# A change to a kernel

A Trainium2 kernel in raw Bass. Each change is traced through the code before it is run; then its result is given, and at the end why.

## The inputs

From the reference program:

~~~python
D_MODEL = 2048
BATCH = 1
SEQ = 256
DEPTH = 1
N_HEADS = 16
N_KV_HEADS = 4
HEAD_DIM = D_MODEL // N_HEADS
GROUP = N_HEADS // N_KV_HEADS
Q_BLOCK = 128
ROPE_THETA = 10000.0
AXIS_DIM = HEAD_DIM // 2
GRID_W = 64
CONV_WIDTH = D_MODEL // 2
CONV_KERNEL = 31
D_FF = 4 * D_MODEL
PLE_DIM = 256
N_BRANCHES = 2
EPS = 1e-6
Q_W = N_HEADS * HEAD_DIM
KV_W = N_KV_HEADS * HEAD_DIM
IN_W = 2 * CONV_WIDTH + Q_W + 2 * KV_W + N_BRANCHES * D_MODEL
kernel_name = "hybrid_conformer_gqa_axial_gated_encoder_block"
_drawn_inputs = setup_inputs
def setup_inputs(seed: int = 0) -> dict:
    key = jax.random.key(seed)
    ks = jax.random.split(key, 24)
    f32 = jnp.float32
    def nrm(k, shape, scale):
        return jax.random.normal(k, shape, f32) * scale
    def gain(k, shape):
        return 1.0 + 0.02 * jax.random.normal(k, shape, f32)
    return {
        "x": nrm(ks[0], (BATCH, SEQ, D_MODEL), 1.0),
        "p": nrm(ks[1], (DEPTH, BATCH, SEQ, PLE_DIM), 1.0),
        "norm_mix": gain(ks[2], (DEPTH, D_MODEL)),
        "w_in": nrm(ks[3], (DEPTH, D_MODEL, IN_W), D_MODEL ** -0.5),
        "w_dw": nrm(ks[4], (DEPTH, CONV_KERNEL, CONV_WIDTH), CONV_KERNEL ** -0.5),
        "conv_ln_g": gain(ks[5], (DEPTH, CONV_WIDTH)),
        "conv_ln_b": nrm(ks[6], (DEPTH, CONV_WIDTH), 0.02),
        "w_conv_proj": nrm(ks[7], (DEPTH, CONV_WIDTH, D_MODEL), CONV_WIDTH ** -0.5),
        "q_norm": gain(ks[8], (DEPTH, HEAD_DIM)),
        "k_norm": gain(ks[9], (DEPTH, HEAD_DIM)),
        "w_attn_proj": nrm(ks[10], (DEPTH, Q_W, D_MODEL), Q_W ** -0.5),
        "w_out": nrm(ks[11], (DEPTH, D_MODEL, D_MODEL), D_MODEL ** -0.5),
        "norm_ffn": gain(ks[12], (DEPTH, D_MODEL)),
        "w_ff1": nrm(ks[13], (DEPTH, D_MODEL, D_FF), D_MODEL ** -0.5),
        "w_ff2": nrm(ks[14], (DEPTH, D_FF, D_MODEL), D_FF ** -0.5),
        "norm_ple": gain(ks[15], (DEPTH, D_MODEL)),
        "w_ple_gate": nrm(ks[16], (DEPTH, D_MODEL, D_MODEL), D_MODEL ** -0.5),
        "w_ple_proj": nrm(ks[17], (DEPTH, PLE_DIM, D_MODEL), PLE_DIM ** -0.5),
        "norm_final": gain(ks[18], (D_MODEL,)),
    }
def setup_inputs(seed=0):
    import zlib
    import numpy as np
    out = dict(_drawn_inputs(seed))
    spreads = {}
    factors = {'norm_mix': 7.076,
     'conv_ln_g': 28.752,
     'conv_ln_b': 29.118,
     'q_norm': 8.0,
     'k_norm': 8.0,
     'norm_ffn': 9.369,
     'norm_ple': 200.0,
     'norm_final': 22.427,
     'p': 8.0,
     'w_ple_gate': 8.0,
     'w_ple_proj': 8.0}
    for name, (base, spread) in spreads.items():
        noise = np.random.default_rng([zlib.crc32(name.encode()), seed]).standard_normal(out[name].shape)
        drawn = base * np.exp(spread * noise) if base else spread * noise
        out[name] = __import__('jax').numpy.asarray(drawn.astype(out[name].dtype))
    for name, factor in factors.items():
        out[name] = (out[name] * factor).astype(out[name].dtype)
    return out
~~~

## The kernel

This version passes the check below. Parts that the changes do not touch are left out, as marked.

~~~python
import concourse.bass as bass
from concourse import mybir
from contextlib import ExitStack
P = 128
T = 256
TT = T // P
D = 2048
KT = D // P
COLS = 512
NB = D // COLS
HD = 128
KVH = 4
GROUP = COLS // HD
CW = D // 2
CT_TILES = CW // P
# ... lines 16 to 20 left out
CHUNK_KT = 2
CHUNK = CHUNK_KT * COLS
LAG = RING - 1
IN_A, IN_B, IN_Q, IN_K, IN_V, IN_GC, IN_GA = 0, 2, 4, 8, 9, 10, 14
JOBS = [("b", 0, 0), ("a", 0, 0), ("b", 1, 0), ("a", 1, 0), ("k", 0, 0), ("v", 0, 0)]
# ... lines 26 to 28 left out
JOBS += [("attn_proj", n, 0) for n in range(NB)]
# ... lines 30 to 35 left out
def rows_of(kind):
    return {"conv_proj": CW, "ple_proj": PLE}.get(kind, D)
def chunks_of(kind):
    return rows_of(kind) // (CHUNK_KT * P)
# ... lines 40 to 42 left out
FIRST = {}
for number, job in enumerate(JOBS):
    FIRST.setdefault(job[0], number)
LOOP_JOBS = 2 * NB
LOOP_FIRST = FIRST["ff1"] + 1
LOOP_COUNT = FF_QUARTERS - 1
# ... lines 49 to 55 stand in the diff
def squared_sums(j):
    kind, _, quarter = JOBS[j]
    return kind in ("out", "ple_gate") or (kind == "ff2" and quarter == FF_QUARTERS - 1)
STEPS = [[] for _ in range(START[-1] + 2 * LAG)]
for j, (kind, _, _) in enumerate(JOBS):
    end = START[j + 1] - 1
    if kind in ("k", "q"):
        for at, step in ((0, "squares0"), (1, "squares1"), (2, "drain"), (3, "rotate0"), (4, "rotate1"), (6, "rotate2"),
                         (8, "turn")):
            STEPS[end + at].append((step, j))
        continue
    STEPS[end].append(("drain", j))
    if squared_sums(j):
        STEPS[end + 1].append(("row_squares", j))
    if turned(j):
        STEPS[end + 3].append(("turn", j))
STEPS[START[0] + 4].append(("rms", 0))
# ... lines 73 to 79 stand in the diff
    STEPS[NORM_START + at].append((step, 0))
STEPS[START[FIRST["out"] + 1] + 5].append(("turn_p", 0))
TURN, SPLIT = {}, {}
for steps in STEPS:
# ... lines 84 to 92 stand in the diff
       "ln_g": (3 * KT, CT_TILES), "ln_b": (3 * KT + CT_TILES, CT_TILES)}
VECS = 3 * KT + 2 * CT_TILES
TAP_ORDER = [TAPS // 2] + [k for k in range(TAPS) if k != TAPS // 2]
TAP_RUN = 4
TAP_COUNT = TAPS * CT_TILES
TAP_START = START[2] + 6
TAPS_AT = [range(0)] * START[-1]
for c in range(TAP_START, START[-1]):
    done = TAPS_AT[c - 1].stop
    busy = any(step[0] in ("rotate0", "rotate1", "rotate2", "scores", "values") for step in STEPS[c - LAG])
    TAPS_AT[c] = range(done, min(done + (1 if busy else 3 if c % 3 == 0 else 2), TAP_COUNT))
X_SQUARES = [TT * NB + which * TT * NB + (TT * GROUP * (1 + KVH) if which else 0) for which in range(4)]
def after(value, per_round, i):
    return value if i is None else value + i * per_round
def program(nc, x, p, norm_mix, w_in, w_dw, conv_ln_g, conv_ln_b, w_conv_proj, q_norm, k_norm,
# ... lines 108 to 111 left out
    weights = {"attn_proj": w_attn_proj, "conv_proj": w_conv_proj, "out": w_out,
               "ple_proj": w_ple_proj, "ple_gate": w_ple_gate}
    in_job = {"a": IN_A, "b": IN_B, "q": IN_Q, "k": IN_K, "v": IN_V, "gate_conv": IN_GC, "gate_attn": IN_GA}
    top = [nc.sbuf_base + 31 & ~31]
    def place(name, shape, dt=f32, at=None):
        size = 2 if dt == bf16 else 4
        for s in shape[1:]:
            size *= s
        offset = top[0] if at is None else at
        if at is None:
# ... lines 122 to 128 stand in the diff
    gate_c = place("gate_c", [P, TT, D])
    gate_a = place("gate_a", [P, TT, D])
    taps_nat = place("taps_nat", [TAPS, CW], at=gates_at)
    vec_nat = place("vec_nat", [VECS, P], at=gates_at + 4 * CW)
    relu = place("relu", [P, TT, COLS], at=gates_at)
    squared = place("squared", [P, TT, COLS], at=gates_at + 4 * TT * COLS)
    ple_out = place("ple_out", [P, NB, TT, COLS], at=gates_at)
# ... lines 136 to 153 stand in the diff
    conv_at = top[0]
    glu_t = place("glu_t", [P, CT_TILES, T])
    conv = place("conv", [P, CT_TILES, T])
    p_nat = place("p_nat", [P, TT, PLE], at=conv_at + 4 * T)
    ln_factor = place("ln_factor", [P, T], at=conv_at)
    cos_nat = place("cos_nat", [P, TT, HD], at=conv_at + 4 * CT_TILES * T)
    sin_nat = place("sin_nat", [P, TT, HD], at=conv_at + 4 * (CT_TILES * T + T))
    gain_nat = place("gain_nat", [P, 2, HD], at=conv_at + 4 * (CT_TILES * T + 2 * T))
# ... lines 162 to 165 left out
    k_tables_at = gates_at + 4 * TT * D
    rope_c = place("rope_cq", [P, TT, HD]), place("rope_ck", [P, TT, HD], at=k_tables_at)
    rope_s = place("rope_sq", [P, TT, HD]), place("rope_sk", [P, TT, HD], at=k_tables_at + 4 * T)
    junk = place("junk", [P, 2, COLS], bf16)
    sum_sq = place("sum_sq", [P, 4, TT, NB])
    mean_sq = place("mean_sq", [P, 4, TT])
    rstd = place("rstd", [P, 4, TT])
    head_sq = place("head_sq", [P, TT * GROUP])
    head_ms = place("head_ms", [P, TT * GROUP])
    minus_half = place("minus_half", [P, TT * GROUP])
    head_factor = place("head_factor", [P, TT * GROUP])
    head_rstd = place("head_rstd", [P, TT * GROUP])
    top_score = place("top_score", [P, GROUP])
    exp_bias = place("exp_bias", [P, GROUP])
    exp_sum = place("exp_sum", [P, GROUP])
    exp_rec = place("exp_rec", [P, GROUP])
    ctx = ExitStack()
    with ctx:
        def sem(name):
            return ctx.enter_context(nc.semaphore(name))
        sums = ctx.enter_context(nc.psum_tensor("sums", [P, 2, TT, COLS], f32))
        turn_ps = ctx.enter_context(nc.psum_tensor("turn_ps", [P, NB * T], f32))
        score_ps = ctx.enter_context(nc.psum_tensor("score_ps", [P, GROUP * T], f32))
# ... lines 189 to 199 left out
        x_turned = sem("x_turned")
        x_high = sem("x_high")
        x_low = sem("x_low")
        tables_ready = sem("tables_ready")
        high_ready = sem("high_ready")
        low_ready = sem("low_ready")
# ... lines 206 to 211 stand in the diff
        turn_done = sem("turn_done")
        turn_high = sem("turn_high")
        turn_moved = sem("turn_moved")
        squares_done = sem("squares_done")
        mean_ready = sem("mean_ready")
        head_mean = sem("head_mean")
# ... lines 218 to 243 left out
        def wait_drained(eng, j, i=None):
            eng.wait_ge(drained[j % 2], after(j // 2 + 1, LOOP_JOBS // 2, i))
# ... lines 246 to 248 left out
        def _(sp):
            x_v = x[0].rearrange("(t p) n -> p t n", p=P)
            def load_x(n):
                cols = slice(n * COLS, (n + 1) * COLS)
                sp.dma_start(x_nat[:, :, cols], x_v[:, :, cols]).then_inc(x_loaded[n], 16)
            def load_tables():
# ... lines 255 to 262 left out
                sp.dma_start(gain_nat[:, 0, :], q_norm.broadcast_to([P, HD])).then_inc(rope_loaded, 16)
                sp.dma_start(gain_nat[:, 1, :], k_norm.broadcast_to([P, HD])).then_inc(rope_loaded, 16)
# ... lines 265 to 282 left out
            sp.dma_start(vec_nat[0:KT, :], norm_mix[0].rearrange("(r n) -> r n", n=P)).then_inc(mix_loaded, 16)
            load_x(0)
            for j in range(LOOP_FIRST):
# ... lines 286 to 291 left out
                if j == FIRST["attn_proj"]:
                    sp.wait_ge(turn_moved, TURN["values", UNITS - 1] + 1)
                    sp.dma_start(x_nat[:, :, :], x_v).then_inc(again_loaded, 16)
# ... lines 295 to 297 left out
                if j == FIRST["ff1"]:
                    wait_drained(sp, FIRST["out"] - 1)
# ... lines 300 to 309 left out
            for t in range(TT):
                for n, ready, count in ((0, out_high, 1), (2, out_low, 1), (1, out_high, 2), (3, out_low, 2)):
                    cols = slice(n * COLS, (n + 1) * COLS)
                    sp.wait_ge(ready, t * 2 + count)
                    sp.dma_start(out_v[:, t, cols], x_nat[:, t, cols]).then_inc(out_stored, 16)
            sp.wait_ge(out_stored, 16 * NB * TT)
        @block.gpsimd
        def _(pool):
# ... lines 318 to 324 left out
            def rms(which, toks=slice(0, TT)):
                means[0] += 1
                pool.wait_ge(mean_ready, means[0])
                pool.tensor_tensor(rstd[:, which, toks], mean_sq[:, which, toks], minus_half[:, toks], ALU.pow)\
# ... lines 329 to 331 left out
            for n in range(1 + KVH):
                pool.wait_ge(squares_done, X_SQUARES[0] + TT * GROUP * (n + 1))
                pool.tensor_scalar(head_ms[:, :], head_sq[:, :], 1.0 / HD, EPS, ALU.mult, ALU.add).then_inc(head_mean, 1)
# ... lines 335 to 338 left out
                pool.tensor_tensor(head_factor[:, :].rearrange("p (t h) -> p t h", t=TT),
                                   head_rstd[:, :].rearrange("p (t h) -> p t h", t=TT),
                                   rstd[:, 0, :].unsqueeze(2).to_broadcast([P, TT, GROUP]), ALU.mult)\
                    .then_inc(factor_ready, 1)
            rms(1)
            rms(2)
            for t in range(TT):
# ... lines 346 to 356 stand in the diff
                    pe.wait_ge(turn_moved, after(TURN[step], NB, i))
            def turn(j, i=None):
                kind, n, _ = JOBS[j]
                cols = slice(n * COLS, (n + 1) * COLS)
                begin_turn(("turn", j), i)
                if kind in ("k", "q"):
                    pe.wait_ge(q_ready, j - FIRST["k"] + 1 - (kind == "q"))
                else:
                    wait_drained(pe, j, i)
                src = {"a": glu[:, :, :], "k": q_nat[:, :, :], "q": q_nat[:, :, :], "conv_proj": gate_c[:, :, cols],
                       "out": x_nat[:, :, cols], "ff1": squared[:, :, :], "ff2": x_nat[:, :, cols]}[kind]
                transposes(turn_ps, src).then_inc(turn_done, 1)
            def scores(u):
                g, t = divmod(u, TT)
# ... lines 371 to 379 stand in the diff
                pe.wait_ge(probs_ready, u + 1)
                for h in range(GROUP):
                    for s in range(TT):
                        last = pe.transpose(turn_ps[:, s * COLS + h * P:s * COLS + (h + 1) * P],
                                            probs[:, h, s * P:(s + 1) * P], ident[:, :])
                last.then_inc(turn_done, 1)
# ... lines 386 to 394 stand in the diff
                pe.wait_ge(exp_ready, UNITS)
                pe.matmul(score_ps[:, which * COLS:which * COLS + T], mean_w[:, :], chan_sum[:, :],
                          start=True, stop=True).then_inc(stat_done, 1)
            def turn_p():
                begin_turn(("turn_p", 0))
                pe.wait_ge(p_loaded, 16)
                for kt in range(PLE // P):
                    for t in range(TT):
                        last = pe.transpose(turn_ps[:, kt * T + t * P:kt * T + (t + 1) * P],
                                            p_nat[:, t, kt * P:(kt + 1) * P], ident[:, :])
# ... lines 405 to 415 stand in the diff
                    source = ("turn_p", 0)
                if b == 0 and n % 2 == 0 and (kind in ("out", "ff2", "ple_gate") or (kind == "ff1" and quarter == 0)):
                    before = {"out": FIRST["conv_proj"], "ff1": FIRST["out"], "ff2": j - NB,
                              "ple_gate": FIRST["ple_proj"] - NB}[kind]
                    source = ("turn", before + n // 2)
                if source:
                    pe.wait_ge(turn_moved, after(TURN[source] + 1, NB, i))
            def products(j, i=None):
                kind, _, _ = JOBS[j]
                hi, lo = {"attn_proj": (b_hi, b_lo), "conv_proj": (c_hi, c_lo), "ff1": (b_hi, b_lo),
                          "ple_proj": (c_hi, c_lo), "ple_gate": (b_hi, b_lo)}.get(kind, (a_hi, a_lo))
# ... lines 427 to 431 left out
                def three_passes(n, tiles):
                    slot = (START[j] + n) % RING
                    for r in range(CHUNK_KT):
                        kt = n * CHUNK_KT + r
                        cols = slice(r * COLS, (r + 1) * COLS)
                        for t in tiles:
                            toks = slice(t * P, (t + 1) * P)
                            dst = sums[:, j % 2, t, :]
                            first, final = kt == 0, kt == count * CHUNK_KT - 1
                            pe.matmul(dst, hi[:, kt, toks], w_hi[:, slot, cols], start=first, stop=False)
                            pe.matmul(dst, hi[:, kt, toks], w_lo[:, slot, cols], start=False, stop=False)
                            last = pe.matmul(dst, lo[:, kt, toks], w_hi[:, slot, cols], start=False, stop=final)
                    return last
                by_chunk = count - RING if j == len(JOBS) - 1 else count
                for n in range(by_chunk):
# ... lines 447 to 454 left out
                    for what, m in STEPS[c]:
                        if what == "turn":
                            turn(m, i)
                        if what == "scores":
                            scores(m)
                        if what == "probs":
                            turn_probs(m)
                        if what == "values":
                            values(m)
# ... lines 464 to 467 left out
                        if what == "turn_p":
                            turn_p()
                for t in range(TT if by_chunk < count else 0):
                    for n in range(by_chunk, count):
                        if t == 0:
                            pe.wait_ge(low_ready, START[j] + n + 1)
                        last = three_passes(n, [t])
                    last.then_inc(tile_done, 1)
# ... lines 476 to 483 stand in the diff
                for ct in range(CT_TILES):
                    last = pe.transpose(sums[:, 1, 1, ct * 32:ct * 32 + TAPS], taps_nat[:, ct * P:(ct + 1) * P],
                                        ident[0:TAPS, 0:TAPS])
                last.then_inc(vecs_turned, 1)
            def warm_up(count):
                for n in range(count):
                    pe.transpose(sums[:, 0, n // NB % TT, n % NB * P:(n % NB + 1) * P], ident[:, :], ident[:, :])
# ... lines 491 to 493 left out
            pe.transpose(sums[:, 1, 0, 0:KT], vec_nat[0:KT, :], ident[0:KT, 0:KT]).then_inc(vecs_turned, 1)
# ... lines 495 to 500 left out
                for j in range(LOOP_FIRST, LOOP_FIRST + LOOP_JOBS):
                    products(j, i)
            for j in range(LOOP_END, len(JOBS)):
                products(j)
        def gain_of(kt, name):
# ... lines 506 to 511 stand in the diff
                return b_hi[:, heads, toks], b_lo[:, heads, toks], None
            if what == "turn_p":
# ... lines 514 to 525 stand in the diff
            def square(src, total, scale=1.0):
                if squares[0] >= 2:
                    act.wait_ge(squares_done, squares[0] - 1)
                act.activation(junk[:, squares[0] % 2, 0:src.shape[1]], src, ACT.Square, scale=scale,
                               accum_out=total).then_inc(squares_done, 1)
                squares[0] += 1
            def sum_squares(which, n):
                for t in range(TT):
                    square(x_nat[:, t, n * COLS:(n + 1) * COLS], sum_sq[:, which, t, n:n + 1])
            def drain(j, i=None):
                kind, n, quarter = JOBS[j]
                cols = slice(n * COLS, (n + 1) * COLS)
                src = sums[:, j % 2]
# ... lines 539 to 543 left out
                if kind == "b":
                    if n:
                        wait_drained(act, j - 1)
                    for t in range(TT):
                        last = act.activation(glu_sig[:, t, :], src[:, t, :], ACT.Sigmoid, scale=rstd[:, 0, t:t + 1])
                    last.then_inc(drained[j % 2], 1)
                if kind in ("k", "q"):
                    if kind == "q":
                        act.wait_ge(turn_done, TURN["turn", j - 1 if n else FIRST["k"]] + 1)
                    act.wait_ge(factor_ready, j - FIRST["k"] + 1 - (kind == "q"))
                    for t in range(TT):
                        for h in range(GROUP):
                            at = t * GROUP + h
                            heads = slice(h * HD, (h + 1) * HD)
                            last = act.activation(q_nat[:, t, heads], src[:, t, heads], ACT.Copy,
                                                  scale=head_factor[:, at:at + 1])
# ... lines 560 to 567 stand in the diff
                        last = act.activation(dst[:, t, cols], src[:, t, :], ACT.Sigmoid, scale=rstd[:, 0, t:t + 1])
                    last.then_inc(drained[j % 2], 1)
                if kind == "ff1":
                    wait_drained(act, j - 1, i)
                    for t in range(TT):
                        last = act.activation(relu[:, t, :], src[:, t, :], ACT.Relu, scale=rstd[:, 1, t:t + 1])
                    last.then_inc(relu_ready, 1)
                if kind == "ple_proj":
                    act.activation(ple_out[:, n, :, :], src, ACT.Copy).then_inc(drained[j % 2], 1)
                if kind == "ple_gate":
                    if n:
                        wait_drained(act, j - 1)
                    for t in range(TT):
                        last = act.activation(ple_sig[:, t, :], src[:, t, :], ACT.Sigmoid, scale=rstd[:, 2, t:t + 1])
                    last.then_inc(sig_ready, 1)
            def head_squares(j, t):
                wait_used(act, START[j + 1] - 1)
                if JOBS[j][0] == "k":
                    act.wait_ge(rstd_ready, 1)
                for h in range(GROUP):
                    at = t * GROUP + h
                    square(sums[:, j % 2, t, h * HD:(h + 1) * HD], head_sq[:, at:at + 1], rstd[:, 0, t:t + 1])
# ... lines 590 to 603 stand in the diff
                src = turn_view(hi)
                if gain:
                    for kt in range(NB):
                        last = act.activation(hi[:, kt, :], src[:, kt, :], ACT.Copy,
                                              scale=gain_of(JOBS[step[1]][1] * NB + kt, gain))
                else:
                    last = act.activation(hi, src, ACT.Copy)
                last.then_inc(turn_high, 1)
            def exponentials(u):
                act.wait_ge(bias_ready, u + 1)
                if u:
                    act.wait_ge(turn_done, TURN["probs", u - 1] + 1)
                for h in range(GROUP):
                    last = act.activation(probs[:, h, :], score_ps[:, h * T:(h + 1) * T], ACT.Exp,
                                          bias=exp_bias[:, h:h + 1], scale=float(HD) ** -0.5,
                                          accum_out=exp_sum[:, h:h + 1])
                last.then_inc(exp_ready, 1)
            def scale_probs(u):
                act.wait_ge(rec_ready, u + 1)
                for h in range(GROUP):
                    last = act.activation(probs[:, h, :], probs[:, h, :], ACT.Copy, scale=exp_rec[:, h:h + 1])
                last.then_inc(probs_ready, 1)
            def after_chunk(c, i=None):
                for what, m in STEPS[c - LAG] if c >= LAG else []:
                    if what == "drain":
                        drain(m, i)
                    if what in ("turn", "probs", "values", "turn_p"):
# ... lines 631 to 638 left out
                    if what == "exp":
                        exponentials(m)
                    if what == "scale":
                        scale_probs(m)
                    if what == "mean":
                        act.wait_ge(centred, 1)
                        act.activation(glu_t[:, :, :], conv[:, :, :], ACT.Square).then_inc(conv_sq, 1)
# ... lines 646 to 648 left out
                    if what == "silu":
                        act.wait_ge(conv_normed, 1)
                        for ct in range(CT_TILES):
                            last = act.activation(conv[:, ct, :], conv[:, ct, :], ACT.Silu,
                                                  bias=gain_of(ct, "ln_b"), scale=gain_of(ct, "ln_g"))
                        last.then_inc(silu_ready, 1)
                    if what == "channels":
                        act.wait_ge(silu_ready, 1)
                        act.activation(c_hi[:, :, :], conv[:, :, :], ACT.Copy).then_inc(chan_high, 1)
            def split_high(j, n, i=None):
# ... lines 659 to 662 left out
                act.activation(w_hi[:, c % RING, :], raw[:, c % RING, :], ACT.Copy).then_inc(high_ready, 1)
                if c in X_PARTS:
                    x_high_parts(X_PARTS[c])
                if c == VECS_AT + LAG:
                    act.wait_ge(vecs_turned, 2)
                    act.activation(vecs[:, KT:VECS], sums[:, 1, 0, P + KT:P + VECS], ACT.Copy).then_inc(vecs_ready, 1)
                    act.activation(taps[:, :, 0:TAPS], sums[:, 1, 1, 0:CT_TILES * 32]
                                   .rearrange("p (c k) -> p c k", k=32)[:, :, 0:TAPS], ACT.Copy).then_inc(vecs_ready, 1)
                if NB <= c < 2 * NB:
# ... lines 672 to 683 stand in the diff
            x_high_parts(0)
            for j in range(LOOP_FIRST):
                for n in range(chunks_of(JOBS[j][0])):
                    split_high(j, n)
            with act.Fori(0, LOOP_COUNT) as i:
                for j in range(LOOP_FIRST, LOOP_FIRST + LOOP_JOBS):
# ... lines 690 to 696 left out
            for t in range(TT):
                act.wait_ge(tile_done, t + 1)
                act.activation(ple_sig[:, t, :], sums[:, last_job % 2, t, :], ACT.Sigmoid, scale=rstd[:, 2, t:t + 1])\
                   .then_inc(sig_ready, 1)
                wait_drained(act, last_job + 2 * t)
                square(x_nat[:, t, last_block * COLS:], sum_sq[:, 3, t, last_block:NB])
                act.wait_ge(rstd_ready, 4 + t)
                for n in range(2):
                    cols = slice(n * COLS, (n + 1) * COLS)
                    act.activation(x_nat[:, t, cols], x_nat[:, t, cols], ACT.Copy, scale=rstd[:, 3, t:t + 1])\
                       .then_inc(out_high, 1)
        @block.vector
        def _(dve):
# ... lines 710 to 714 left out
            def mean_squares(which, toks=slice(0, TT)):
                settle(dve.tensor_reduce(mean_sq[:, which, toks], sum_sq[:, which, toks, :], AX.X, ALU.add))
                dve.tensor_scalar(mean_sq[:, which, toks], mean_sq[:, which, toks], 1.0 / D, EPS, ALU.mult, ALU.add)\
                   .then_inc(mean_ready, 1)
            def rotate_partners(j):
# ... lines 720 to 722 left out
                for t in range(TT):
                    src = q_nat[:, t, :].rearrange(halves, h=GROUP, a=2, s=2)
                    dst = rotated[:, t, :].rearrange(halves, h=GROUP, a=2, s=2)
                    table = rope_s[which][:, t, :].rearrange("p (a s f) -> p a s f", a=2, s=2)
                    for s in range(2):
                        last = dve.tensor_tensor(dst[:, :, :, s, :], src[:, :, :, 1 - s, :],
                                                 table[:, :, s, :].unsqueeze(1).to_broadcast([P, GROUP, 2, HD // 4]),
                                                 ALU.mult)
                settle(last)
            def rotate_own(j):
                which = int(JOBS[j][0] == "k")
                for t in range(TT):
                    src = q_nat[:, t, :].rearrange("p (h d) -> p h d", h=GROUP)
                    last = dve.tensor_tensor(src, src, rope_c[which][:, t, :].unsqueeze(1).to_broadcast([P, GROUP, HD]),
                                             ALU.mult)
                last.then_inc(own_ready, 1)
            def rotate_sum(j):
                dve.wait_ge(own_ready, j - FIRST["k"] + 1 - (JOBS[j][0] == "q"))
                dve.tensor_tensor(q_nat[:, :, :], q_nat[:, :, :], rotated[:, :, :], ALU.add).then_inc(q_ready, 1)
            def drain(j, i=None):
                kind, n, quarter = JOBS[j]
                cols = slice(n * COLS, (n + 1) * COLS)
                src = sums[:, j % 2]
                done = drained[j % 2]
                if kind in ("a", "attn_proj", "conv_proj", "out", "ff2"):
                    wait_used(dve, START[j + 1] - 1, i)
                if kind == "a":
                    wait_drained(dve, j - 1)
                    dve.wait_ge(rstd_ready, 1)
                    if n:
                        dve.wait_ge(turn_done, TURN["turn", j - 2] + 1)
# ... lines 754 to 759 stand in the diff
                        wait_drained(dve, FIRST["attn_proj"] - 1)
                        wait_drained(dve, FIRST["attn_proj"] - 2)
                    dve.tensor_tensor(gate_a[:, :, cols], src, gate_a[:, :, cols], ALU.mult).then_inc(done, 1)
                if kind == "conv_proj":
                    settle(dve.tensor_tensor(gate_c[:, :, cols], src, gate_c[:, :, cols], ALU.mult))
                    dve.tensor_tensor(gate_c[:, :, cols], gate_c[:, :, cols], gate_a[:, :, cols], ALU.add)\
                       .then_inc(done, 1)
                if kind == "out":
                    if n == 0:
                        dve.wait_ge(again_loaded, 16)
                    dve.tensor_tensor(x_nat[:, :, cols], src, x_nat[:, :, cols], ALU.add).then_inc(done, 1)
                if kind == "ff2":
                    dve.tensor_tensor(x_nat[:, :, cols], src, x_nat[:, :, cols], ALU.add).then_inc(done, 1)
                if kind == "ff1":
                    dve.wait_ge(relu_ready, after(quarter * NB + n + 1, NB, i))
                    dve.wait_ge(turn_done, after(TURN["turn", j], NB, i))
                    for t in range(TT):
                        last = dve.scalar_tensor_tensor(out=squared[:, t, :], in0=src[:, t, :],
                                                        scalar=rstd[:, 1, t:t + 1], in1=relu[:, t, :],
                                                        op0=ALU.mult, op1=ALU.mult)
                    last.then_inc(done, 1)
                if kind == "ple_gate":
                    dve.wait_ge(sig_ready, n + 1)
                    wait_drained(dve, FIRST["ple_proj"] + n)
                    settle(dve.tensor_tensor(ple_sig[:, :, :], ple_sig[:, :, :], ple_out[:, n, :, :], ALU.mult))
                    dve.tensor_tensor(x_nat[:, :, cols], x_nat[:, :, cols], ple_sig[:, :, :], ALU.add).then_inc(done, 1)
            def move(step, i=None):
                hi, lo, gain = stationary_of(step)
                src = turn_view(hi)
                dve.wait_ge(turn_high, after(SPLIT[step] + 1, NB, i))
                if gain:
                    for kt in range(NB):
                        last = dve.scalar_tensor_tensor(out=lo[:, kt, :], in0=src[:, kt, :],
                                                        scalar=gain_of(JOBS[step[1]][1] * NB + kt, gain),
                                                        in1=hi[:, kt, :].bitcast(f32), op0=ALU.mult, op1=ALU.subtract)
                else:
                    last = dve.tensor_tensor(lo, src, hi.bitcast(f32), ALU.subtract)
                last.then_inc(turn_moved, 1)
            def biases(u):
                dve.wait_ge(scores_done, u + 1)
                settle(dve.tensor_reduce(top_score[:, :], score_ps[:, :].rearrange("p (h s) -> p h s", h=GROUP),
                                         AX.X, ALU.max))
                dve.tensor_scalar(exp_bias[:, :], top_score[:, :], -float(HD) ** -0.5, None, ALU.mult)\
# ... lines 803 to 806 left out
            def tap(m):
                run, at = divmod(m, TAPS * TAP_RUN)
                k, ct = TAP_ORDER[at // TAP_RUN], run * TAP_RUN + at % TAP_RUN
                if at == 0:
                    dve.wait_ge(turn_moved, TURN["turn", 1 + 2 * run] + 1)
                shift = k - TAPS // 2
                lo, hi = max(0, -shift), min(T, T - shift)
                factor = taps[:, ct, k:k + 1]
                if at < TAP_RUN:
                    dve.tensor_scalar(conv[:, ct, :], glu_t[:, ct, :], factor, None, ALU.mult).then_inc(tap_done, 1)
                    return
                dve.wait_ge(tap_done, m - TAP_RUN + 1)
                dve.scalar_tensor_tensor(out=conv[:, ct, lo:hi], in0=glu_t[:, ct, lo + shift:hi + shift], scalar=factor,
                                         in1=conv[:, ct, lo:hi], op0=ALU.mult, op1=ALU.add).then_inc(tap_done, 1)
            def after_chunk(c, i=None):
                for what, m in STEPS[c - LAG] if c >= LAG else []:
# ... lines 823 to 843 left out
                    if what == "mean":
                        dve.wait_ge(stat_done, 1)
                        mean = score_ps[:, 0:T].unsqueeze(1).to_broadcast([P, CT_TILES, T])
                        dve.tensor_tensor(conv[:, :, :], conv[:, :, :], mean, ALU.subtract).then_inc(centred, 1)
# ... lines 848 to 851 left out
                    if what == "variance":
                        dve.wait_ge(stat_done, 2)
                        dve.tensor_scalar(ln_factor[:, :], score_ps[:, COLS:COLS + T], EPS, None, ALU.add)\
# ... lines 855 to 857 left out
                        factor = ln_factor[:, :].unsqueeze(1).to_broadcast([P, CT_TILES, T])
                        dve.tensor_tensor(conv[:, :, :], conv[:, :, :], factor, ALU.mult).then_inc(conv_normed, 1)
                    if what == "channels":
                        dve.wait_ge(chan_high, 1)
                        dve.tensor_tensor(c_lo[:, :, :], conv[:, :, :], c_hi[:, :, :].bitcast(f32), ALU.subtract)\
                           .then_inc(chan_ready, 1)
            def split_low(j, n, i=None):
                c = START[j] + n
                dve.wait_ge(high_ready, after(c + 1, LOOP_CHUNKS, i))
                dve.tensor_tensor(w_lo[:, c % RING, :], raw[:, c % RING, :], w_hi[:, c % RING, :].bitcast(f32),
                                  ALU.subtract).then_inc(low_ready, 1)
                if c in X_PARTS:
                    x_low_parts(X_PARTS[c])
# ... lines 871 to 875 left out
            def rope_tables():
                dve.wait_ge(rope_loaded, 64)
                for which in range(2):
                    dve.tensor_tensor(rope_c[which][:, :, :], cos_nat[:, :, :],
                                      gain_nat[:, which, :].unsqueeze(1).to_broadcast([P, TT, HD]), ALU.mult)
                    gain = gain_nat[:, which, :].rearrange("p (a s f) -> p a s f", a=2, s=2)
                    for t in range(TT):
                        sine = sin_nat[:, t, :].rearrange("p (a s f) -> p a s f", a=2, s=2)
                        dst = rope_s[which][:, t, :].rearrange("p (a s f) -> p a s f", a=2, s=2)
                        for s in range(2):
                            last = dve.tensor_tensor(dst[:, :, s, :], sine[:, :, s, :], gain[:, :, 1 - s, :], ALU.mult)
# ... lines 887 to 900 stand in the diff
                    split_low(j, n)
            with dve.Fori(0, LOOP_COUNT) as i:
                for j in range(LOOP_FIRST, LOOP_FIRST + LOOP_JOBS):
                    for n in range(chunks_of(JOBS[j][0])):
                        split_low(j, n, i)
# ... lines 906 to 909 left out
            for n in range(NB - 1):
                cols = slice(n * COLS, (n + 1) * COLS)
                dve.wait_ge(squares_done, X_SQUARES[3] - TT * (NB - 1 - n))
                dve.tensor_tensor(x_nat[:, :, cols], x_nat[:, :, cols],
                                  final_gain[:, cols].unsqueeze(1).to_broadcast([P, TT, COLS]), ALU.mult)\
                   .then_inc(gained, 1)
            last_job, last_block = len(JOBS) - 1, NB - 1
            last_cols = slice(last_block * COLS, D)
            for t in range(TT):
                dve.wait_ge(sig_ready, NB + t)
                settle(dve.tensor_tensor(ple_sig[:, t, :], ple_sig[:, t, :], ple_out[:, last_block, t, :], ALU.mult))
                dve.tensor_tensor(x_nat[:, t, last_cols], x_nat[:, t, last_cols], ple_sig[:, t, :], ALU.add)\
                   .then_inc(drained[last_job % 2], 1)
                dve.wait_ge(squares_done, X_SQUARES[3] - TT + t + 1)
                mean_squares(3, slice(t, t + 1))
                dve.wait_ge(rstd_ready, 4 + t)
                dve.tensor_scalar(x_nat[:, t, CW:CW + COLS], x_nat[:, t, CW:CW + COLS], rstd[:, 3, t:t + 1], None,
                                  ALU.mult).then_inc(out_low, 1)
                dve.scalar_tensor_tensor(out=x_nat[:, t, last_cols], in0=x_nat[:, t, last_cols],
                                         scalar=rstd[:, 3, t:t + 1], in1=final_gain[:, last_cols],
                                         op0=ALU.mult, op1=ALU.mult).then_inc(out_low, 1)
INPUTS = ["x", "p", "norm_mix", "w_in", "w_dw", "conv_ln_g", "conv_ln_b", "w_conv_proj", "q_norm", "k_norm",
          "w_attn_proj", "w_out", "norm_ffn", "w_ff1", "w_ff2", "norm_ple", "w_ple_gate", "w_ple_proj", "norm_final"]
def rope_constants():
    import numpy as np
    grid, theta, axis = 64, 10000.0, HD // 2
# ... lines 936 to 958 left out
~~~

## The check

Each version is built for the chip and then run in the instruction-level simulator with its race detector on. The run must end, and the outputs must be finite and agree with the reference within bounds. A version can fail by a data race, a semaphore race, a deadlock, NaN or inf, wrong values, a read of memory that it has not written, or a refusal by the build. The simulator fills memory that was never written with NaN and refuses most reads of bytes that still belong to an earlier tile.

## Change 1, to the kernel above

~~~diff
--- before.py
+++ after.py
@@ -49,7 +49,7 @@
 LOOP_END = LOOP_FIRST + LOOP_JOBS * LOOP_COUNT
 LOOP_CHUNKS = START[LOOP_FIRST + LOOP_JOBS] - START[LOOP_FIRST]
 UNITS = KVH * TT
-UNIT_JOB = FIRST["q"] + 3
+UNIT_JOB = FIRST["q"] + KVH
 def turned(j):
     kind, _, quarter = JOBS[j]
     return kind in ("a", "k", "q", "conv_proj", "out", "ff1") or (kind == "ff2" and quarter == FF_QUARTERS - 1)
@@ -73,7 +73,7 @@
 STEPS[START[FIRST["ff1"]] + 3].append(("rms", 1))
 STEPS[START[FIRST["ple_proj"]] + 3].append(("rms", 2))
 for u in range(UNITS):
-    for at, step in ((4, "scores"), (5, "exp"), (6, "sums"), (7, "scale"), (9, "probs"), (11, "values")):
+    for at, step in ((1, "scores"), (2, "exp"), (3, "sums"), (4, "scale"), (6, "probs"), (10, "values")):
         STEPS[START[UNIT_JOB + u] + at].append((step, u))
 NORM_START = START[FIRST["attn_proj"]] + 5
 for at, step in ((0, "conv_sum"), (3, "mean"), (5, "square_sum"), (8, "variance"), (11, "silu"), (13, "channels")):
@@ -84,9 +84,9 @@
     for step in steps:
         if step[0] in ("turn", "probs", "values", "turn_p"):
             TURN[step] = len(TURN)
-            if step[0] in ("values", "turn_p") or (step[0] == "turn" and JOBS[step[1]][0] not in ("a", "k", "q")):
+            if step[0] != "turn" or JOBS[step[1]][0] != "a":
                 SPLIT[step] = len(SPLIT)
-X_PARTS = {0: 1, 2: 2, 4: 3}
+X_PARTS = {1: 1, 2: 2, 4: 3}
 X_TURNS = {0: 2, 2: 3}
 VECS_AT = 4
 VEC = {"norm_mix": (0, KT), "norm_ffn": (KT, KT), "norm_ple": (2 * KT, KT),
@@ -122,7 +122,11 @@
             top[0] += (size + 31) // 32 * 32
         return nc.alloc_sbuf_tensor_at(name, shape, dt, offset=offset)
     a_hi, a_lo = place("a_hi", [P, KT, T], f32r), place("a_lo", [P, KT, T], f32r)
+    b_at = top[0]
     b_hi, b_lo = place("b_hi", [P, KT, T], f32r), place("b_lo", [P, KT, T], f32r)
+    last_heads = 4 * (UNITS // TT - 1) * GROUP * T
+    k_lo = place("k_lo", [P, KVH, T], f32r, at=b_at + last_heads)
+    v_lo = place("v_lo", [P, TT, COLS], f32r, at=b_at + 4 * KT * T + last_heads)
     raw = place("raw", [P, RING, CHUNK])
     w_hi, w_lo = place("w_hi", [P, RING, CHUNK], f32r), place("w_lo", [P, RING, CHUNK], f32r)
     gates_at = top[0]
@@ -136,18 +140,21 @@
     ple_sig = place("ple_sig", [P, TT, COLS], at=gates_at + 4 * TT * D)
     final_gain = place("final_gain", [P, D], at=gates_at + 4 * TT * (D + COLS))
     shared_at = top[0]
-    q_t = place("q_t", [P, KVH, GROUP, T])
+    q_hi = place("q_hi", [P, KVH, GROUP, T], f32r)
+    q_lo = place("q_lo", [P, TT, KVH, GROUP // TT, T], f32r, at=gates_at + 4 * TT * D)
     c_hi = place("c_hi", [P, CT_TILES, T], f32r, at=shared_at)
     c_lo = place("c_lo", [P, CT_TILES, T], f32r, at=shared_at + 4 * CT_TILES * T)
     x_at = top[0]
-    k_t = place("k_t", [P, KVH, T])
-    v_nat = place("v_nat", [P, TT, COLS])
+    k_hi = place("k_hi", [P, KVH, T], f32r)
+    v_hi = place("v_hi", [P, TT, COLS], f32r)
     q_nat = place("q_nat", [P, TT, COLS])
+    rotated_at = top[0]
     rotated = place("rotated", [P, TT, COLS])
+    probs_lo = place("probs_lo", [P, TT, GROUP * P], f32r, at=rotated_at)
     x_nat = place("x_nat", [P, TT, D], at=x_at)
     probs_at = top[0]
     probs = place("probs", [P, GROUP, T])
-    probs_t = place("probs_t", [P, TT, GROUP * P])
+    probs_hi = place("probs_hi", [P, TT, GROUP * P], f32r)
     chan_sum = place("chan_sum", [P, T], at=probs_at)
     glu_sig = place("glu_sig", [P, TT, COLS], at=probs_at)
     glu = place("glu", [P, TT, COLS], at=probs_at + 4 * TT * COLS)
@@ -206,6 +213,7 @@
         chunk_used = sem("chunk_used")
         drained = [sem("drained0"), sem("drained1")]
         sig_ready = sem("sig_ready")
+        v_high = sem("v_high")
         relu_ready = sem("relu_ready")
         own_ready = sem("own_ready")
         q_ready = sem("q_ready")
@@ -346,11 +354,13 @@
                 rms(3, slice(t, t + 1))
         @block.tensor
         def _(pe):
-            def transposes(dst, src):
+            def transposes(dst, src, each=None):
                 for kt in range(NB):
                     for t in range(TT):
                         last = pe.transpose(dst[:, kt * T + t * P:kt * T + (t + 1) * P],
                                             src[:, t, kt * P:(kt + 1) * P], ident[:, :])
+                    if each is not None:
+                        last.then_inc(each, 1)
                 return last
             def begin_turn(step, i=None):
                 if TURN[step]:
@@ -371,9 +381,12 @@
                 pe.wait_ge(turn_moved, TURN["turn", FIRST["q"] + g] + 1)
                 if u:
                     pe.wait_ge(exp_ready, u)
+                toks = slice(t * P, (t + 1) * P)
                 for h in range(GROUP):
-                    last = pe.matmul(score_ps[:, h * T:(h + 1) * T], q_t[:, g, h, t * P:(t + 1) * P],
-                                     k_t[:, g, :], start=True, stop=True)
+                    dst = score_ps[:, h * T:(h + 1) * T]
+                    pe.matmul(dst, q_hi[:, g, h, toks], k_hi[:, g, :], start=True, stop=False)
+                    pe.matmul(dst, q_hi[:, g, h, toks], k_lo[:, g, :], start=False, stop=False)
+                    last = pe.matmul(dst, q_lo[:, h // TT, g, h % TT, toks], k_hi[:, g, :], start=False, stop=True)
                 last.then_inc(scores_done, 1)
             def turn_probs(u):
                 begin_turn(("probs", u))
@@ -386,9 +399,12 @@
             def values(u):
                 begin_turn(("values", u))
                 wait_drained(pe, FIRST["v"])
+                dst = turn_ps[:, 0:COLS]
+                head = slice(u // TT * HD, (u // TT + 1) * HD)
                 for s in range(TT):
-                    last = pe.matmul(turn_ps[:, 0:COLS], v_nat[:, s, u // TT * HD:(u // TT + 1) * HD],
-                                     probs_t[:, s, :], start=(s == 0), stop=(s == TT - 1))
+                    pe.matmul(dst, v_hi[:, s, head], probs_hi[:, s, :], start=(s == 0), stop=False)
+                    pe.matmul(dst, v_hi[:, s, head], probs_lo[:, s, :], start=False, stop=False)
+                    last = pe.matmul(dst, v_lo[:, s, head], probs_hi[:, s, :], start=False, stop=(s == TT - 1))
                 last.then_inc(turn_done, 1)
             def channel_mean(which):
                 pe.wait_ge(conv_summed, which + 1)
@@ -405,11 +421,12 @@
                 last.then_inc(turn_done, 1)
             def wait_stationary(j, n, i):
                 kind, b, quarter = JOBS[j]
-                if kind == "b" and b == 0 and n % 2 == 0:
-                    pe.wait_ge(x_low, n // 2 + 1)
+                if kind == "b" and b == 0:
+                    pe.wait_ge(x_low, (n + 1) * CHUNK_KT)
                 source = None
-                if kind == "attn_proj" and b == 0 and n == 0:
-                    source = ("values", UNITS - 1)
+                last_group = (KVH - 1) * GROUP // CHUNK_KT
+                if kind == "attn_proj" and b == 0 and n in (0, last_group):
+                    source = ("values", UNITS - 1 if n else UNITS - 1 - TT)
                 if kind == "conv_proj" and b == 0 and n == 0:
                     pe.wait_ge(chan_ready, 1)
                 if kind == "ple_proj" and b == 0 and n == 0:
@@ -476,8 +493,8 @@
             def turn_x(n):
                 pe.wait_ge(x_loaded[n], 16)
                 if n >= 2:
-                    pe.wait_ge(x_low, n - 1)
-                transposes((turn_ps, score_ps)[n % 2], x_nat[:, :, n * COLS:(n + 1) * COLS]).then_inc(x_turned, 1)
+                    pe.wait_ge(x_low, (n - 1) * NB)
+                transposes((turn_ps, score_ps)[n % 2], x_nat[:, :, n * COLS:(n + 1) * COLS], x_turned)
             def turn_vectors():
                 pe.wait_ge(vecs_loaded, 16 * len(VEC))
                 pe.transpose(sums[:, 1, 0, P:P + VECS], vec_nat[:, :], ident[0:VECS, 0:VECS])
@@ -506,6 +523,8 @@
             return vecs[:, VEC[name][0] + kt:VEC[name][0] + kt + 1]
         def stationary_of(step):
             what, m = step
+            if what == "probs":
+                return probs_hi[:, :, :], probs_lo[:, :, :], None
             if what == "values":
                 toks = slice(m % TT * P, (m % TT + 1) * P)
                 heads = slice(m // TT * GROUP, (m // TT + 1) * GROUP)
@@ -514,12 +533,18 @@
                 return c_hi[:, 0:PLE // P, :], c_lo[:, 0:PLE // P, :], None
             kind, n, _ = JOBS[m]
             kts = slice(n * NB, (n + 1) * NB)
+            if kind == "k":
+                return k_hi[:, :, :], k_lo[:, :, :], None
+            if kind == "q":
+                return q_hi[:, n, :, :].rearrange("p (a b) t -> p a b t", a=TT), q_lo[:, :, n, :, :], None
             if kind in ("conv_proj", "ff1"):
                 return a_hi[:, kts, :], a_lo[:, kts, :], None
             return b_hi[:, kts, :], b_lo[:, kts, :], {"out": "norm_ffn", "ff2": "norm_ple"}[kind]
         def turn_view(ap):
-            tiles, toks = ap.shape[1], ap.shape[2]
-            return turn_ps[:, 0:tiles * toks].rearrange("p (k t) -> p k t", k=tiles)
+            shape = ap.shape[1:]
+            if len(shape) == 3:
+                return turn_ps[:, :].rearrange("p (a b t) -> p a b t", a=shape[0], b=shape[1])
+            return turn_ps[:, 0:shape[0] * shape[1]].rearrange("p (k t) -> p k t", k=shape[0])
         @block.scalar
         def _(act):
             squares = [0]
@@ -560,8 +585,8 @@
                     last.then_inc(drained[j % 2], 1)
                 if kind == "v":
                     for t in range(TT):
-                        last = act.activation(v_nat[:, t, :], src[:, t, :], ACT.Copy, scale=rstd[:, 0, t:t + 1])
-                    last.then_inc(drained[j % 2], 1)
+                        last = act.activation(v_hi[:, t, :], src[:, t, :], ACT.Copy, scale=rstd[:, 0, t:t + 1])
+                    last.then_inc(v_high, 1)
                 if kind in ("gate_conv", "gate_attn"):
                     dst = gate_c if kind == "gate_conv" else gate_a
                     for t in range(TT):
@@ -590,14 +615,8 @@
             def move(step, i=None):
                 act.wait_ge(turn_done, after(TURN[step] + 1, NB, i))
                 if step not in SPLIT:
-                    what, m = step
-                    if what == "probs":
-                        dst = probs_t[:, :, :].rearrange("p s n -> p (s n)")
-                    else:
-                        kind, n, _ = JOBS[m]
-                        dst = k_t[:, :, :] if kind == "k" else q_t[:, n, :, :] if kind == "q" \
-                            else glu_t[:, n * NB:(n + 1) * NB, :]
-                        dst = dst.rearrange("p k t -> p (k t)")
+                    n = JOBS[step[1]][1]
+                    dst = glu_t[:, n * NB:(n + 1) * NB, :].rearrange("p k t -> p (k t)")
                     act.activation(dst, turn_ps[:, :], ACT.Copy).then_inc(turn_moved, 1)
                     return
                 hi, _, gain = stationary_of(step)
@@ -672,12 +691,11 @@
                     sum_squares(0, c - NB)
                 after_chunk(c, i)
             def x_high_parts(n):
-                act.wait_ge(x_turned, n + 1)
                 src = (turn_ps, score_ps)[n % 2]
                 for kt in range(NB):
-                    last = act.activation(a_hi[:, n * NB + kt, :], src[:, kt * T:(kt + 1) * T], ACT.Copy,
-                                          scale=gain_of(n * NB + kt, "norm_mix"))
-                last.then_inc(x_high, 1)
+                    act.wait_ge(x_turned, n * NB + kt + 1)
+                    act.activation(a_hi[:, n * NB + kt, :], src[:, kt * T:(kt + 1) * T], ACT.Copy,
+                                   scale=gain_of(n * NB + kt, "norm_mix")).then_inc(x_high, 1)
             act.wait_ge(vecs_turned, 1)
             act.activation(vecs[:, 0:KT], sums[:, 1, 0, 0:KT], ACT.Copy).then_inc(vecs_ready, 1)
             act.wait_ge(vecs_ready, 1)
@@ -754,6 +772,12 @@
                     for t in range(TT):
                         last = dve.scalar_tensor_tensor(out=glu[:, t, :], in0=src[:, t, :], scalar=rstd[:, 0, t:t + 1],
                                                         in1=glu_sig[:, t, :], op0=ALU.mult, op1=ALU.mult)
+                    last.then_inc(done, 1)
+                if kind == "v":
+                    dve.wait_ge(v_high, 1)
+                    for t in range(TT):
+                        last = dve.scalar_tensor_tensor(out=v_lo[:, t, :], in0=src[:, t, :], scalar=rstd[:, 0, t:t + 1],
+                                                        in1=v_hi[:, t, :].bitcast(f32), op0=ALU.mult, op1=ALU.subtract)
                     last.then_inc(done, 1)
                 if kind == "attn_proj":
                     if n == 0:
@@ -887,14 +911,13 @@
                 last.then_inc(tables_ready, 1)
                 dve.wait_ge(tables_ready, 1)
             def x_low_parts(n):
-                dve.wait_ge(x_high, n + 1)
                 src = (turn_ps, score_ps)[n % 2]
                 for kt in range(NB):
                     at = n * NB + kt
-                    last = dve.scalar_tensor_tensor(out=a_lo[:, at, :], in0=src[:, kt * T:(kt + 1) * T],
-                                                    scalar=gain_of(at, "norm_mix"), in1=a_hi[:, at, :].bitcast(f32),
-                                                    op0=ALU.mult, op1=ALU.subtract)
-                last.then_inc(x_low, 1)
+                    dve.wait_ge(x_high, at + 1)
+                    dve.scalar_tensor_tensor(out=a_lo[:, at, :], in0=src[:, kt * T:(kt + 1) * T],
+                                             scalar=gain_of(at, "norm_mix"), in1=a_hi[:, at, :].bitcast(f32),
+                                             op0=ALU.mult, op1=ALU.subtract).then_inc(x_low, 1)
             x_low_parts(0)
             for j in range(LOOP_FIRST):
                 for n in range(chunks_of(JOBS[j][0])):
~~~

### Trace

1. Hunks in order.
   - UNIT_JOB moves to q+4, and the unit steps move to 1, 2, 3, 4, 6, 10.
   - SPLIT now covers k, q and probs. X_PARTS part 1 moves to chunk 1.
   - k_lo and v_lo overlay the tops of b_hi and b_lo. q_lo overlays gate_a, and probs_lo overlays rotated.
   - New semaphore v_high.
   - `transposes` may increment a semaphore once per kt.
   - Scores and values become three-term f32r products.
   - attn_proj waits at n=0 and n=6. x_low, x_high and x_turned now count 16 kt tiles rather than 4 parts.
   - `stationary_of` and `turn_view` gain cases. The v drain is split between ACT and DVE.

2. k_lo and v_lo bytes. last_heads = 4*3*4*256 = 12288, so each 4096 B tile covers kt 12..15 of b_hi or b_lo. Does values(6) spoil what unit 7 still reads?
   - Its move writes tokens 0..127, floats 0-127, 256-383, 512-639 and 768-895 of each block.
   - k_lo of group 3 is floats 768-1023, last read by scores(7) at S7+1. values(6) is issued at S6+10 = S7+2 (8 chunks per job), and the move waits for its turn_done, so the PE has finished that read.
   - v_lo of head 3 is floats 384-511 and 896-1023. These miss the token-0 half, and only values(7)'s own move writes them.

3. q_lo against gate_a. Its float address is a*2048+g*512+b*256+t, so group g is exactly gate_a columns g*512..g*512+511. The job order is partly left out. With q, gate_conv, gate_attn in turn, gate_attn n drains at START[q+9+n]-1, while group n is last read at START[q+5+2n]+1. For n=3 that is START[q+12]-1 against START[q+11]+1. The k rope tables in the same bytes are used by DVE before its q0 move. No overlap under that order.

4. probs_lo over rotated. For q3, rotate2 stands at START[q+4]+5 and probs(0) at +6. Both the last read (`rotate_sum`) and the new write are DVE instructions in that order, and the move also waits for turn_high. For the reload of x_nat, SP waits for values(7) to be moved, which follows every read of probs_lo.

5. Could that SP wait starve the weights? values(7) now stands at START[attn_proj]+2, so its move follows chunk START+2+LAG. RING is not printed. The visible tiles without the ring take about 160,000 bytes and each ring slot takes 12288, so RING is about 4 and the move needs chunk START+5, one of attn_proj's own 8. Whether its weight loads precede the wait lies in left-out lines 286 to 291, so no deadlock can be claimed. On PE, n=0 waits for values(5), enough for kt 0..11. n=6 waits for values(7), issued at chunk 2.

6. Three-term scores. Heads 0 and 1 share one bank of score_ps. The second head's start=True clears the bits only after the first group has ended, and the data stays. q_lo's index `h // TT, g, h % TT` matches the a, b split of `turn_view`. All operands are f32r in SBUF, and outputs are 256 or 512 columns in one bank.

7. The v drain. DVE waits for v_high 1, incremented after ACT's last v_hi write, so the two PSUM reads are in turn. `last.then_inc(done, 1)` keeps one increment of drained[1]. DVE's call sites for drain and move are left out, but the printed functions are consistent with SPLIT.

8. Counts at the start. Chunk n of b0 waits for x_low 2(n+1): 2, 4, 6 up to 16. turn_x(2) waits for 4 and turn_x(3) for 8. Part 1 runs at chunk 1, part 2 at 2 and part 3 at 4, against PE needs at chunks 2, 4 and 6. Counts and order agree with no cycle.

9. The finer handoff, in banks. turn_ps is [P, 1024] fp32, and kt takes 256 floats: kt 0 is bytes 0-1023 and kt 1 bytes 1024-2047, both in its first 2 KiB bank. kt 2 and 3 share the second.
   - `last.then_inc(each, 1)` raises x_turned to 1 after kt 0, and PE goes straight on to the two transposes of kt 1 in that bank.
   - ACT passes `act.wait_ge(x_turned, n * NB + kt + 1)` with 1 and reads kt 0.
   - What holds PE back? Inside `transposes` there is no wait. What holds ACT back? Only count 1; the vecs_ready wait concerns vecs, whose transpose is issued before kt 0 and kt 1. Nothing printed orders ACT's read of kt 0 after PE's write of kt 1.
   - In the removed code the increment stood after all four kt and ACT waited once.

10. The same question for the readers. `then_inc(x_high, 1)` after kt 0 lets DVE read kt 0 (`dve.wait_ge(x_high, at + 1)`) while ACT reads kt 1 in the same bank. Before, x_high came after ACT's last read. The Trainium skill's PSUM page states that two engines on one bank and quadrant at once collide, whether the bytes are disjoint or both accesses are reads, and that colliding readers mostly get wrong data. All 128 partitions are used, so quadrants give no escape. This recurs for every part: part 1 in score_ps, then parts 2 and 3.

11. Weighing. The overlays, turn numbering and three-term products hold on the printed lines. The fault met first is the missing order between PE writes, ACT reads and DVE reads within one bank during the x turns. Byte ranges are disjoint, so values would stay right if only bytes were compared; the bank rule makes it a conflict. The forecast is a data race through a PSUM bank conflict, with doubt over how strictly banks are modelled.

Verdict before the run: it fails with a data race (chance of passing: 40 in 100).

### Result

The version failed with a data race.

~~~text
PsumBankConflict: PSUM bank conflict (core 0): Activation READ(turn_ps) and the earlier PE WRITE(turn_ps) both use PSUM bank 4, partitions 0-31, and nothing orders them: the earlier instruction is PE instruction #17 and engine Activation is only synchronized with PE instructions through #15.
Prior Instruction I-1401 :  PE Matmult out=[dt.float32@turn_ps_set+384:[[1024, 128], [1, 128]]] in=[dt.float32@ident_89_set:[[128, 128], [1, 128]], dt.float32@x_nat_76_set+2176:[[4096, 128], [1, 128]]] start_tensor_calc=True stop_tensor_calc=True is_transpose=True tile_size=(128, 128) tile_position=(0, 0)  update:S[x_turned]++1
Current Instruction I-7287 : ACT Activation wait:S[x_turned]>=1 out=[dt.float32r@a_hi_49_set:[[4096, 128], [1, 256]]] in=[dt.float32@turn_ps_set:[[1024, 128], [1, 256]], 0, dt.float32@vecs_91_set:[[64, 128], [1, 1]], 0] func=ActivationFunctionType.Copy  update:S[x_high]++1
~~~

## Trying a fix

Steps 9 and 10 found it. `x_turned>=1` covers PE only through #15, while #17 writes turn_ps+384, kt 1, in bank 4. ACT must wait for both kt of a bank, and DVE for both ACT reads; `x_high` repeats the slip. Waits suffice; increments may stay.

~~~diff
--- before.py
+++ after.py
@@ -694,5 +694,5 @@
                 src = (turn_ps, score_ps)[n % 2]
                 for kt in range(NB):
-                    act.wait_ge(x_turned, n * NB + kt + 1)
+                    act.wait_ge(x_turned, n * NB + (kt | 1) + 1)
                     act.activation(a_hi[:, n * NB + kt, :], src[:, kt * T:(kt + 1) * T], ACT.Copy,
                                    scale=gain_of(n * NB + kt, "norm_mix")).then_inc(x_high, 1)
@@ -915,5 +915,5 @@
                 for kt in range(NB):
                     at = n * NB + kt
-                    dve.wait_ge(x_high, at + 1)
+                    dve.wait_ge(x_high, (at | 1) + 1)
                     dve.scalar_tensor_tensor(out=a_lo[:, at, :], in0=src[:, kt * T:(kt + 1) * T],
                                              scalar=gain_of(at, "norm_mix"), in1=a_hi[:, at, :].bitcast(f32),
~~~

A kt takes 256 floats, so each pair fills one bank. ACT now waits for 2, 4, up to 16 on `x_turned`, DVE for the same on `x_high`; each total is still 16, and neither wait adds a cycle. `x_low` still counts kt tiles, so PE's waits hold. The remaining risk is a fault that the early stop hid, above all the SP wait for values(7), whose place among the weight loads rests on left-out lines. Chance of passing: 80 in 100.

The patched version failed with a data race.

~~~text
RaceCondition: Single-core race (core 0)
WRITE(probs_lo_75) without proper synchronization with prior op READ(rotated_74) which is DVE instruction #298, but this WRITE is only synchronized with DVE instructions through #292.
Prior Instruction I-9773 : DVE TensorTensor wait:S[own_ready]>=5 out=[dt.float32@q_nat_73_set:[[1024, 128], [1, 1024]]] in=[dt.float32@q_nat_73_set:[[1024, 128], [1, 1024]], dt.float32@rotated_74_set:[[1024, 128], [1, 1024]]] op=AluOpType.add  update:S[q_ready]++1
Current Instruction I-9779 : DVE TensorTensor wait:S[turn_high]>=5 out=[dt.float32r@probs_lo_75_set:[[1024, 128], [1, 1024]]] in=[dt.float32@turn_ps_set:[[1024, 128], [1, 1024]], dt.float32@probs_hi_78_set:[[1024, 128], [1, 1024]]] op=AluOpType.subtract  update:S[turn_moved]++1
  Fil
~~~

### A second try, on top of the first

The x-turn conflict no longer shows; a fault that it hid does. `own_ready>=5` marks `rotate_sum` of the last q job, DVE #298, which reads `rotated`. `turn_high>=5` marks the `probs(0)` move: SPLIT holds k and three q turns before it, and that move precedes the last q turn. The change put `probs_lo` at `rotated_at`, and DVE now writes it. PE may turn the probabilities without waiting for the last `q_ready`, so the wait does not prove #298 complete, and DVE is synchronized only through #292. Step 4 leaned on DVE program order, which does not count as completion. The repair can supply `q_ready` 1 + KVH = 5 before this write. Only `probs(0)` needs it: later moves follow it. `q_lo` over the k tables is safe, since the first q turn waits for its `q_ready`.

~~~diff
--- before.py
+++ after.py
@@ -812,4 +812,6 @@
                 src = turn_view(hi)
                 dve.wait_ge(turn_high, after(SPLIT[step] + 1, NB, i))
+                if step == ("probs", 0):
+                    dve.wait_ge(q_ready, 1 + KVH)
                 if gain:
                     for kt in range(NB):
~~~

`q_ready` gets one increment for k and one for each of four q jobs, and the fifth belongs to the `rotate_sum` that DVE issues one step earlier, so the wait must end and orders the last read of `rotated` before `probs_lo`. It adds no cycle. The open risks are the reload of `x_nat`, whose wait may precede weight loads in left-out lines, and another overlay further on. The other overlays hold on a recount, which favours a pass. Chance of passing: 79 in 100.

The patched version passed the check.

The runs confirm that the two patches together clear both reported faults; the result was not run on a chip. They cure them: the waits supply completions that the code lacked. ACT gives up reading the first kt of a bank while PE turns the second, and DVE likewise behind ACT; handoff per bank stays. The `x_high` hunk was not tested alone. The doubt over the SP wait, which rested on left-out lines, did not show as a deadlock.

## Why change 1 failed

The Trainium skill's PSUM page decides the first fault: two engines conflict by bank and 32-partition quadrant, not by bytes, readers included. Before the change the increments after all four kt protected these lines.

The second fault follows another rule: a DVE write over bytes that an earlier DVE instruction read needs proof that the read completed, and issue order is not that proof for the check. Before the change no probabilities were placed over `rotated`, and ACT made their single copy into `probs_t`, which does not overlap `rotated`.

A chip would be at risk from the first fault too: the PSUM page reports `PSUM_COLLISION` and wrong data for colliding readers whenever the accesses overlap in time.

The trace in hindsight. The forecast was right. Step 9 decided the first fault, and the message confirms it. Its remark on the vecs transpose leaned on left-out lines, and the message's bound at #15 bears it out. Step 10's conflict between ACT and DVE was not run alone.

Step 4 closed `probs_lo` over `rotated` too easily, on DVE program order and turn_high. That wait proves nothing here: the probs(0) turn stands at +6, before q3's turn at +7, so only DVE queue order separated `rotate_sum` from the write. Step 11 repeated the error when it said that the overlays hold. The second run failed there, and the patched version adds the wait for `q_ready`.

Steps 3 and 5 rested on left-out job order and RING. The patched version keeps those overlays and that SP wait, and its pass settles both doubts for the check.

To carry over. When a PSUM handoff between engines is made finer, compute how many pieces share a 2 KiB bank in the same 32-partition quadrant, and check that the count for which the next engine waits covers the last access of the engine before it to that bank and quadrant, readers against readers included. The increments themselves may stay finer, as they do in the patched version. When a new tile overlays an old one, look for a completion wait behind the last read, not just queue order.
